# A change to a kernel

A Trainium2 kernel in Tile for eight cores. Each change is traced through the code before it is run; then its result is given, and at the end why.

## The inputs

From the reference program:

~~~python
D_MODEL = 1024
BATCH = 1
SEQ = 1024
DEPTH = 1
CHUNK = 64
SGU_CHUNK = 128
SGU_WIDTH = D_MODEL // 2
SGU_GROUPS = 4
SGU_GROUP_DIM = SGU_WIDTH // SGU_GROUPS
MLSTM_WIDTH = D_MODEL // 2
MLSTM_HEADS = 4
MLSTM_V_DIM = MLSTM_WIDTH // MLSTM_HEADS
MLSTM_QK_DIM = MLSTM_V_DIM // 2
QK_TOTAL = MLSTM_HEADS * MLSTM_QK_DIM
CONV_WIDTH = 4
MIX_WIDTH = SGU_WIDTH + MLSTM_WIDTH
IN_WIDTH = 2 * SGU_WIDTH + 2 * QK_TOTAL + 2 * MLSTM_WIDTH + 2 * MLSTM_HEADS
D_FF = ((8 * D_MODEL // 3 + 127) // 128) * 128
EPS = 1e-6
kernel_name = "hybrid_sgu_mlstm_macaron_block"
_drawn_inputs = setup_float32
def setup_float32(seed: int = 0) -> dict:
    key = jax.random.key(0)
    ks = jax.random.split(key, 24)
    def nrm(k, shape, scale):
        return jax.random.normal(k, shape, jnp.float32) * scale
    return {
        "x": nrm(ks[0], (BATCH, SEQ, D_MODEL), 1.0),
        "ffn1_norm": 1.0 + nrm(ks[1], (DEPTH, D_MODEL), 0.02),
        "ffn1_w_gate": nrm(ks[2], (DEPTH, D_MODEL, D_FF), D_MODEL ** -0.5),
        "ffn1_w_up": nrm(ks[3], (DEPTH, D_MODEL, D_FF), D_MODEL ** -0.5),
        "ffn1_w_down": nrm(ks[4], (DEPTH, D_FF, D_MODEL), D_FF ** -0.5),
        "mix_norm": 1.0 + nrm(ks[5], (DEPTH, D_MODEL), 0.02),
        "w_in": nrm(ks[6], (DEPTH, D_MODEL, IN_WIDTH), D_MODEL ** -0.5),
        "sgu_ln_g": 1.0 + nrm(ks[7], (DEPTH, SGU_WIDTH), 0.02),
        "sgu_ln_b": nrm(ks[8], (DEPTH, SGU_WIDTH), 0.02),
        "sgu_w": nrm(ks[9], (DEPTH, SGU_GROUPS, SGU_CHUNK, SGU_CHUNK), SGU_CHUNK ** -0.5),
        "sgu_b": 1.0 + nrm(ks[10], (DEPTH, SGU_GROUPS, SGU_CHUNK), 0.1),
        "conv_w": nrm(ks[11], (DEPTH, CONV_WIDTH, 2 * QK_TOTAL), CONV_WIDTH ** -0.5),
        "conv_b": nrm(ks[12], (DEPTH, 2 * QK_TOTAL), 0.02),
        "igate_b": nrm(ks[13], (DEPTH, MLSTM_HEADS), 0.1),
        "fgate_b": jnp.linspace(3.0, 6.0, MLSTM_HEADS, dtype=jnp.float32)[None, :]
                    + nrm(ks[14], (DEPTH, MLSTM_HEADS), 0.1),
        "mh_norm": 1.0 + nrm(ks[15], (DEPTH, MLSTM_WIDTH), 0.02),
        "w_out": nrm(ks[16], (DEPTH, MIX_WIDTH, D_MODEL), MIX_WIDTH ** -0.5),
        "ffn2_norm": 1.0 + nrm(ks[17], (DEPTH, D_MODEL), 0.02),
        "ffn2_w_gate": nrm(ks[18], (DEPTH, D_MODEL, D_FF), D_MODEL ** -0.5),
        "ffn2_w_up": nrm(ks[19], (DEPTH, D_MODEL, D_FF), D_MODEL ** -0.5),
        "ffn2_w_down": nrm(ks[20], (DEPTH, D_FF, D_MODEL), D_FF ** -0.5),
        "final_norm": 1.0 + nrm(ks[21], (D_MODEL,), 0.02),
    }
def setup_float32(seed=0):
    import zlib
    import numpy as np
    out = dict(_drawn_inputs(seed))
    spreads = {}
    factors = {'ffn1_norm': 5.295,
     'mix_norm': 3.153,
     'sgu_ln_g': 89.904,
     'sgu_ln_b': 94.918,
     'conv_b': 37.14,
     'igate_b': 200.0,
     'mh_norm': 200.0,
     'ffn2_norm': 36.043,
     'final_norm': 20.845,
     'sgu_b': 14.236}
    for name, (base, spread) in spreads.items():
        noise = np.random.default_rng([zlib.crc32(name.encode()), seed]).standard_normal(out[name].shape)
        drawn = base * np.exp(spread * noise) if base else spread * noise
        out[name] = __import__('jax').numpy.asarray(drawn.astype(out[name].dtype))
    for name, factor in factors.items():
        out[name] = (out[name] * factor).astype(out[name].dtype)
    return out
def setup_inputs():
    return {k: jnp.asarray(v).astype(jnp.bfloat16) for k, v in setup_float32(0).items()}
~~~

## The kernel

This version passes the check below. Parts that the changes do not touch are left out, as marked.

~~~python
import numpy as np
import ml_dtypes
from concourse import mybir, bass
from concourse.libnrt import (
    get_dma_mask_from_physical,
    PhysicalAddress,
    logical_to_physical_core_id,
)
BF = mybir.dt.bfloat16
F32 = mybir.dt.float32
ALU = mybir.AluOpType
ACTF = mybir.ActivationFunctionType
AX = mybir.AxisListType
POOL = mybir.EngineType.Pool
EPS = 1e-6
NT = 11
def input_shard_spec():
    s = {}
    for f in ("ffn1", "ffn2"):
        s[f + "_w_gate"] = (None, None, "hbm")
        s[f + "_w_up"] = (None, None, "hbm")
        s[f + "_w_down"] = (None, "hbm", None)
    s["x"] = (None, ("core_a", "core_b"), None)
    return s
def _peer(arm, r):
    lg = arm.logical - arm.logical % 8 + r
    ph = logical_to_physical_core_id(lg, arm.node_id_4)
    pa = PhysicalAddress.from_phys(ph, node_id=arm.node_id_4)
    return pa, get_dma_mask_from_physical(arm.pa.phys, ph)
def kernel(tc, ins, outs):
    nc = tc.nc
    out = outs[0]
    def after(inst, other, why):
        tc.add_manual_dep(
            inst.ins,
            other.ins.name,
            mybir.DependencyInfo(
                mybir.DependencyClass.Sync, mybir.DependencyReason.DATA
            ),
            reason=why,
        )
    bfn = ml_dtypes.bfloat16
# ... lines 43 to 56 left out
    e4_np = np.concatenate(
        [np.eye(4, dtype=np.float32), np.ones((4, 128), np.float32)], axis=1
    )
    nsel_np = np.zeros((4, 6, 128), np.float32)
    for h in range(4):
        nsel_np[h, h, :] = -1.0
        nsel_np[h, 4 + h // 2, 64 * (h % 2) : 64 * (h % 2) + 64] = -1.0
    cb_d = nc.inline_tensor(cb_np, name="cbd")
    idf_d = nc.inline_tensor(np.eye(4, dtype=np.float32), name="idfd")
    tab_d = nc.inline_tensor(tab_np, name="tabd")
    e4_d = nc.inline_tensor(e4_np, name="e4d")
    nsel_d = nc.inline_tensor(nsel_np.reshape(4, 768).astype(bfn), name="nseld")
    with tc.sbuf_pool(name="sb", bufs=1) as pool, tc.psum_pool(
        name="ps", bufs=8
    ) as psum:
        def T(shape, dt, name, tag=None, bufs=1):
            if tag:
                return pool.tile(shape, dt, name=name, tag=tag, bufs=bufs)
            return pool.tile(shape, dt, name=name)
        cnt = [0]
        def PS(dt=F32):
            cnt[0] += 1
            n = "p%d" % cnt[0]
            if dt == F32:
                return psum.tile([128, 512], F32, name=n, tag="ps")
            return psum.tile([128, 1024], BF, name=n, tag="ps")
        xo = T([128, 1024], BF, "xo")
        xpp = T([128, 1024], BF, "xpp", "xpp")
        xT = T([128, 2, 8, 128], BF, "xT")
        cb = T([128, 384], BF, "cb")
        ident, negm, ones = cb[:, 0:128], cb[:, 128:256], cb[:, 256:384]
        idf = T([4, 4], F32, "idf")
        tab = T([128, 32], F32, "tab")
        e4 = T([4, 132], F32, "e4")
        nsel = T([4, 768], BF, "nsel")
        half = T([128, 8], F32, "half")
        wg_ = T([128, 8, 1408], BF, "wg_")
        wu_ = T([128, 8, 1408], BF, "wu_")
# ... lines 95 to 98 left out
        halo = T([128, 8, 12], BF, "halo")
        stg = T([128, 8, 8], F32, "stg")
        cst = T([128, 8, 258], BF, "cst")
        allx = T([128, 8, 1024], BF, "allx")
        wz = T([128, 512], BF, "wz")
        nc.vector.memset(wz[:], 0.0)
        nc.vector.memset(half[:], -0.5)
        nc.gpsimd.memset(allx[:, 0:3, :], 0.0)
        nc.vector.memset(allx[:, 3:8, :], 0.0)
        nc.sync.dma_start(out=cb[:], in_=cb_d[:, :])
        apid = nc.scalar.partition_id()
        pid = nc.sync.partition_id()
        hb = apid % 2
        wdma = []
        def wload(o, i, gate=None):
            d = nc.sync.dma_start(out=o, in_=i)
            if len(wdma) >= 2:
                after(d, wdma[-2], "pace")
            if gate is not None:
                after(d, gate, "gate")
            wdma.append(d)
            return d
        def bc(dst, src):
            nc.sync.dma_start(out=dst, in_=src.partition_broadcast(128))
        def gload(name, src):
            g = T([128, 1024], BF, name, "gbt", 2)
            bc(g[:], src)
            return g
        def strided(dst, src):
            nc.sync.dma_start(
                out=dst, in_=src.rearrange("(c p) -> p c", p=128),
                allow_slow_non_contiguous=True,
            )
        nc.scalar.dma_start(out=xo[:], in_=ins["x"][0, bass.ds(hb * 128, 128), :])
        g1 = gload("g1", ins["ffn1_norm"][0])
        nc.scalar.dma_start(out=xpp[:], in_=ins["x"][0, bass.ds(128 - hb * 128, 128), :])
        nc.scalar.preload_act_table(ACTF.Silu)
        sgw = T([128, 4, 128], BF, "sgw", "tW")
        cw = T([128, 4, 5], BF, "cw")
        lng = T([128, 4], BF, "lng")
        lnb = T([128, 512], BF, "lnb", "tE")
        bsb = T([128, 512], BF, "bsb", "tyb")
# ... lines 141 to 193 left out
        gm = gload("gm", ins["mix_norm"][0])
        WI = ins["w_in"][0]
        def win_load(c0, c1, gate=None):
            return wload(
                win[:, :, c0:c1], WI[:, c0:c1].rearrange("(k p) c -> p k c", p=128), gate
            )
        win_load(2560, 2568)
        for c0 in (1280, 1024, 1536, 1792, 512, 768, 0, 256, 2048, 2304):
            win_load(c0, c0 + 256)
        def wo(k, n):
            return (wg_ if n == 0 else wu_)[:, k, 640:1152]
        def wo_load(k0, n, gate=None):
            wload(
                (wg_ if n == 0 else wu_)[:, k0 : k0 + 4, 640:1152],
                ins["w_out"][0, k0 * 128 : (k0 + 4) * 128, n * 512 : n * 512 + 512].rearrange(
                    "(k p) c -> p k c", p=128
                ),
                gate,
            )
        sqj = T([128, 1024], BF, "sqj")
        def rstd_of(ss, n, name, eps=EPS):
            w = ss.shape[-1]
            v = T([128, w], F32, name + "v")
            nc.gpsimd.tensor_scalar(v[:], ss, 1.0 / n, eps, ALU.mult, ALU.add)
            r = T([128, w], F32, name + "r")
            nc.gpsimd.tensor_tensor(r[:], v[:], half[:, 0:w], ALU.pow)
            return r
        def norm_begin(name):
            return (
                T([128, 2], F32, name + "ss"),
                T([128, 1024], F32, name + "xg", "xg"),
                name,
            )
        def norm_half(st, xin, g, n):
            ss, xg, _ = st
            c = slice(n * 512, n * 512 + 512)
            nc.scalar.activation(sqj[:, c], xin[:, c], ACTF.Square, accum_out=ss[:, n : n + 1])
            nc.vector.tensor_tensor(xg[:, c], xin[:, c], g[:, c], ALU.mult)
        def norm_rstd(st):
            ss, xg, name = st
            v = T([128, 1], F32, name + "u")
            nc.gpsimd.tensor_scalar(v[:], ss[:, 0:1], ss[:, 1:2], 1024.0 * EPS, ALU.add, ALU.add)
            r = T([128, 1], F32, name + "r")
            nc.gpsimd.tensor_tensor(r[:], v[:], half[:, 0:1], ALU.pow)
            return r
        def warm(n):
            p = PS()
            for _ in range(n):
                nc.tensor.matmul(p[:], wz[:, 0:128], wz[:], start=True, stop=True)
        def norm_T(st, dst):
            ss, xg, name = st
            r = norm_rstd(st)
            xn = T([128, 1024], BF, name + "xn", "xn")
            for q in range(2):
                s = slice(q * 512, q * 512 + 512)
                nc.vector.tensor_scalar(xn[:, s], xg[:, s], r[:, 0:1], 32.0, ALU.mult, ALU.mult)
                pt = PS(BF)
                for k in range(4):
                    kk = q * 4 + k
                    nc.tensor.transpose(
                        pt[:, k * 128 : k * 128 + 128],
                        xn[:, kk * 128 : kk * 128 + 128],
                        ident,
                    )
                src = pt[:, 0:512].rearrange("p (k t) -> p k t", k=4)
                if q == 0:
                    nc.scalar.copy(dst[:, 0:4, :], src)
                else:
                    nc.vector.tensor_copy(dst[:, 4:8, :], src)
        NS = 4
        def ffn_mm(p, j, o, t0, t1):
            c = slice(j * 128, j * 128 + 128)
            for w, oo in ((wg_, 0), (wu_, 256)):
                for k in range(8):
                    nc.tensor.matmul(
                        p[:, oo + t0 * 128 : oo + t1 * 128].rearrange(
                            "p (b t) -> p b t", b=t1 - t0
                        ),
                        w[:, k, c],
                        xT[:, t0:t1, k, :],
                        start=(k == 0),
                        stop=(k == 7),
                    )
        def ffn_act(name, p, j):
            sg = pool.tile([128, 256], F32, name=name + "sg%d" % j, tag="sg", bufs=2)
            nc.scalar.activation(sg[:], p[:, 0:256], ACTF.Silu)
            nc.vector.tensor_tensor(hff[:, j, :], sg[:], p[:, 256:512], ALU.mult)
        def ffn_up(name):
            ps = []
            for j in range(NS):
                p = PS()
                ffn_mm(p, j, 0, 0, 1)
                ps.append(p)
            for j in range(NS):
                ffn_mm(ps[j], j, 0, 1, 2)
                ffn_act(name, ps[j], j)
            for j in range(NS, NT):
                p = PS()
                ffn_mm(p, j, 0, 0, 2)
                ffn_act(name, p, j)
        def ffn_down(b, n):
            p = PS()
            for k in range(NT):
                nc.tensor.matmul(
                    p[:],
                    hff[:, k, b * 128 : b * 128 + 128],
                    wd_[:, k, n * 512 : n * 512 + 512],
                    start=(k == 0),
                    stop=(k == NT - 1),
                )
            return p
        shared = [recvP[:], halo[:], stg[:], cst[:], allx[:], xT[:, 1, :, :]]
        with tc.manual_schedule(engines={mybir.EngineType.PE, mybir.EngineType.Activation, mybir.EngineType.DVE, POOL}), tc.collective(replica_groups=[list(range(8))], shared_outs=shared, sems=10) as cc:
            s = cc.sems
            def pair_send(dst, src, sem):
                for arm in tc.SwitchCoreId([POOL], n=128):
                    cc.remote_dma(
                        dst, src, remote_sem=sem, pid=arm.pa.pnc ^ 1,
                        routing_id=arm.pa.rid, dma_engine_mask=0xFFFF,
                    )
                return cc.wait_inc(sem, 16, acquire=[dst])
            def ffn(name, resid, sems, dst, nst, g, xr):
                ffn_up(name)
                sp = T([128, 1024], BF, name + "sp", "xpp")
                for n in range(2):
                    c = slice(n * 512, n * 512 + 512)
                    p = ffn_down(1, n)
                    nc.vector.tensor_copy(sp[:, n * 512 : n * 512 + 256], p[:, 0:256])
                    nc.scalar.copy(sp[:, n * 512 + 256 : n * 512 + 512], p[:, 256:512])
                    w = pair_send(recvP[:, c], sp[:, c], sems[n])
                for n in range(2):
                    c = slice(n * 512, n * 512 + 512)
                    p = ffn_down(0, n)
                    nc.vector.scalar_tensor_tensor(
                        xr[:, c], recvP[:, c], 0.5, resid[:, c], ALU.mult, ALU.add
                    )
                    nc.vector.scalar_tensor_tensor(
                        dst[:, c], p[:], 0.5, xr[:, c], ALU.mult, ALU.add
                    )
                    norm_half(nst, dst, g, n)
                return w
            sta = norm_begin("n1a")
            for n in range(2):
                norm_half(sta, xo, g1, n)
            norm_T(sta, xT[:, 0, :, :])
            stb = norm_begin("n1b")
            for n in range(2):
                norm_half(stb, xpp, g1, n)
            norm_T(stb, xT[:, 1, :, :])
            diag = T([128, 4, 5, 128], BF, "diag")
            for c in range(4):
                nc.gpsimd.tensor_tensor(
# ... lines 346 to 357 left out
            v1 = T([128, 4, 129], BF, "v1")
            nc.gpsimd.memset(v1[:, :, 128:129], 1.0)
            hred = T([128, 4, 3], F32, "hred")
            wT = T([128, 4, 128], BF, "wT")
            Q = T([128, 512], F32, "Q")
            rsf = T([128, 4, 8], F32, "rsf")
            nc.gpsimd.tensor_copy(rsf[:], tab[:, 24:32].unsqueeze(1).to_broadcast([128, 4, 8]))
            x1 = T([128, 1024], F32, "x1", "x1")
            st2 = norm_begin("n2")
            xr1 = T([128, 1024], F32, "xr1", "xr")
            ffn("f1", xo, s[0:2], x1, st2, gm, xr1)
            nc.scalar.preload_act_table(ACTF.Softplus)
            wo_load(0, 0)
            wo_load(4, 0)
            g2 = gload("g2", ins["ffn2_norm"][0])
            pw = PS(BF)
            for g in range(4):
                nc.tensor.transpose(pw[:, g * 128 : g * 128 + 128], sgw[:, g, :], ident)
            nc.scalar.copy(wT[:], pw[:, 0:512].rearrange("p (g t) -> p g t", g=4))
            nc.gpsimd.memset(wT[64:128, :, 0:64], 0.0)
            pq = PS()
            for g in range(4):
                nc.tensor.matmul(
                    pq[:, g * 128 : g * 128 + 128], lnb[:, g * 128 : g * 128 + 128],
                    wT[:, g, :], start=True, stop=True,
                )
            warm(10)
            hT = T([128, 8, 128], BF, "hT")
            norm_T(st2, hT)
            pg = PS()
# ... lines 388 to 438 left out
            )
            w_stat = cc.wait_inc(s[3], inc, acquire=[stg[:]])
            wo_load(0, 1, w_stat)
            wo_load(4, 1, w_stat)
# ... lines 443 to 445 left out
            nc.scalar.activation(wge[:], wgt[:], ACTF.Exp)
            def tokmm(c0):
                p = PS()
                for k in range(8):
                    nc.tensor.matmul(
                        p[:], hT[:, k, :], win[:, k, c0 : c0 + 512],
                        start=(k == 0), stop=(k == 7),
                    )
                return p
            nc.vector.tensor_tensor(Q[:], pq[:], bsb[:], ALU.add)
            pvm = tokmm(1536)
            nc.vector.tensor_copy(v1[:, :, 0:128], pvm[:].rearrange("p (h v) -> p h v", h=4))
            hsel = T([128, 12, 8], F32, "hsel")
            nc.vector.tensor_tensor(
                hsel[:], halo[:].rearrange("p r c -> p c r"),
# ... lines 461 to 463 left out
                hred[:], hsel[:].rearrange("p (k t) r -> p k t r", k=4), AX.X, ALU.add
            )
            nc.vector.tensor_copy(qkr[:, :, 1:4], hred[:])
            q2 = T([128, 4, 128], BF, "q2")
            pcs_ = {}
            def conv(hf):
                pc = PS()
                for c in range(2):
                    ch = hf * 2 + c
                    nc.tensor.matmul(
                        pc[:, c * 128 : c * 128 + 128], diag[:, ch, 4, :], ones,
                        start=True, stop=False,
                    )
                    for j in (3, 2, 1, 0):
                        nc.tensor.matmul(
                            pc[:, c * 128 : c * 128 + 128], diag[:, ch, j, :],
                            qkr[:, ch, 1 + j : 129 + j], start=False, stop=(j == 0),
                        )
                pcs_[hf] = pc
            def conv_act(hf):
                pc = pcs_[hf]
                th = T([128, 256], F32, "th%d" % hf)
                nc.scalar.activation(th[:], pc[:, 0:256], ACTF.Tanh, scale=0.5)
                nc.vector.scalar_tensor_tensor(
                    q2[:, hf * 2 : hf * 2 + 2, :].rearrange("p c t -> p (c t)"),
                    th[:], 1.0, pc[:, 0:256], ALU.add, ALU.mult,
                )
            pu = PS()
            def u_mm(c):
                for k in range(8):
                    nc.tensor.matmul(
                        pu[:, c * 128 : c * 128 + 128], win[:, k, c * 128 : c * 128 + 128],
                        hT[:, k, :], start=(k == 0), stop=(k == 7),
                    )
            conv(1)
            conv(0)
            u_mm(0)
            conv_act(1)
            k2 = q2[:, 2:4, :]
            pkt = PS(BF)
            for c in range(2):
                nc.tensor.transpose(pkt[:, c * 128 : c * 128 + 128], k2[:, c, :], ident)
            kw = T([128, 4, 64], BF, "kw")
            nc.vector.scalar_tensor_tensor(
                kw[:], pkt[:, 0:256].rearrange("p (h d) -> p h d", h=4), 1.0 / 32,
                wge[:].unsqueeze(2).to_broadcast([128, 4, 64]), ALU.mult, ALU.mult,
            )
            u_mm(1)
            C = T([128, 2, 129], BF, "C")
            pcs = [PS(), PS()]
            for p_ in range(2):
                nc.tensor.matmul(
                    pcs[p_][:, 0:258], kw[:, 2 * p_ : 2 * p_ + 2, :].rearrange("p h d -> p (h d)"),
                    v1[:, 2 * p_ : 2 * p_ + 2, :].rearrange("p h v -> p (h v)"),
                    start=True, stop=True,
                )
            nc.vector.tensor_copy(C[0:64, 0, :], pcs[0][0:64, 0:129])
            nc.scalar.copy(C[0:64, 1, :], pcs[1][0:64, 0:129])
            nc.vector.tensor_copy(C[64:128, 0, :], pcs[0][64:128, 129:258])
            nc.scalar.copy(C[64:128, 1, :], pcs[1][64:128, 129:258])
            inc = cc.remote_dma_broadcast_einops(
                cst[:], C[:].rearrange("p a v -> p (a v)"), remote_sem=s[4],
                repeat="R p c -> S p R c",
            )
            w_state = cc.wait_inc(s[4], inc, acquire=[cst[:]])
            conv_act(0)
            lt, ng = tab[:, 8:16], tab[:, 16:24]
            def bh(a):
                return a.unsqueeze(1).to_broadcast([128, 4, 8])
# ... lines 533 to 571 left out
            nc.vector.scalar_tensor_tensor(fle[:], bcol, -1.0, mt[:], ALU.mult, ALU.subtract)
            Mt = T([4, 128], BF, "Mt")
            nc.vector.tensor_scalar(Mt[:], Mb[:], mpc[:, 0:1], None, ALU.max)
            alr = T([128, 2, 8], F32, "alr")
            nc.scalar.activation(alr[:], t3r[:], ACTF.Exp)
            fl_ = T([128, 4], F32, "fl_")
            nc.scalar.activation(fl_[:], fle[:], ACTF.Exp)
            pv = tokmm(512)
            pe_ = PS()
            for h in range(4):
                c = slice(h * 128, h * 128 + 128)
                nc.tensor.matmul(pe_[:, c], nsel[:, c], Mt[:], start=True, stop=False)
                nc.tensor.matmul(pe_[:, c], ident, negm, start=False, stop=True)
            ps2 = PS()
            for p_ in range(2):
                c = slice(p_ * 128, p_ * 128 + 128)
                nc.tensor.matmul(
                    ps2[:, c], nsel[:, 512 + p_ * 128 : 640 + p_ * 128], Mt[:], start=True, stop=True
                )
            pss = [PS(), PS()]
            for hh in range(2):
# ... lines 593 to 595 left out
                        pss[hh][:, p_ * 128 : p_ * 128 + 128], k2[lo : lo + 64, p_, :],
                        q2[lo : lo + 64, p_, :], start=True, stop=True,
                    )
            dg = T([128, 2, 7, 128], BF, "dg")
            for p_ in range(2):
                for r in range(7):
                    nc.vector.tensor_scalar(dg[:, p_, r, :], ident, alr[:, p_, r : r + 1], None, ALU.mult)
            E = T([128, 512], BF, "E", "tE")
# ... lines 604 to 610 left out
            W = T([128, 512], BF, "W", "tW")
            E_ = E[:].rearrange("p (a b t) -> p a b t", a=2, b=2)
            W_ = W[:].rearrange("p (a b t) -> p a b t", a=2, b=2)
# ... lines 614 to 622 left out
            )
            u_mm(2)
            u_mm(3)
            gv = T([128, 512], F32, "gv", "gv")
            nc.scalar.activation(gv[:], pv[:], ACTF.Gelu_apprx_tanh)
            bst = T([128, 6], F32, "bst")
            nc.vector.bn_stats(bst[:], gv[:])
            mv = T([128, 2], F32, "mv")
            nc.vector.bn_aggr(mv[:], bst[:])
            lr = rstd_of(mv[:, 1:2], 1.0, "ln")
            pcmb = PS()
            for p_ in range(2):
                for r in range(7):
                    nc.tensor.matmul(
                        pcmb[:, p_ * 129 : p_ * 129 + 129], dg[:, p_, r, :],
                        cst[:, r, p_ * 129 : p_ * 129 + 129], start=(r == 0), stop=(r == 6),
                    )
            Cs = T([128, 2, 129], BF, "Cs")
            nc.vector.tensor_copy(Cs[:], pcmb[:, 0:258].rearrange("p (a v) -> p a v", a=2))
            po_ = tokmm(2048)
            to = T([128, 512], F32, "to", "to2")
            nc.scalar.activation(to[:], po_[:], ACTF.Tanh, scale=0.5)
            uT = T([128, 512], BF, "uT")
            nc.scalar.activation(uT[:], pu[:], ACTF.Gelu_apprx_tanh)
            pn = [PS(), PS()]
            def pnh(h):
                return pn[h % 2][:, (h // 2) * 129 : (h // 2) * 129 + 129]
# ... lines 650 to 657 left out
                        pnh(h), q2s[lo : lo + 64, p_, :], Cs[lo : lo + 64, p_, :],
                        start=False, stop=True,
                    )
            Gt = to
            nc.vector.scalar_tensor_tensor(Gt[:], to[:], 1.0, mhh[:], ALU.add, ALU.mult)
            vn = T([128, 512], BF, "vn", "tmhn")
            nc.vector.tensor_scalar(vn[:], gv[:], mv[:, 0:1], lr[:, 0:1], ALU.subtract, ALU.mult)
            pP = PS()
            for g in range(4):
                c = slice(g * 128, g * 128 + 128)
# ... lines 668 to 698 left out
            nc.gpsimd.tensor_tensor(rs_[:], D2[:], half[:, 0:4], ALU.pow)
            yT = T([128, 8, 128], BF, "yT")
            mx = T([128, 512], F32, "mx", "gv")
            for g in range(2):
                c = slice(g * 128, g * 128 + 128)
                nc.vector.scalar_tensor_tensor(
                    mx[:, c], pP[:, c], lngf[:, g : g + 1], Q[:, c], ALU.mult, ALU.add
                )
            yb = T([128, 512], BF, "yb", "tyb")
            for h in range(4):
                c = slice(h * 128, h * 128 + 128)
                rsc = rs_[:, (h % 2) * 2 + h // 2 : (h % 2) * 2 + h // 2 + 1]
                if h < 2:
                    nc.vector.tensor_scalar(yb[:, c], nG[:, h, :], rsc, None, ALU.mult)
                else:
                    nc.scalar.mul(yb[:, c], nG[:, h, :], rsc)
            for g in range(2, 4):
                c = slice(g * 128, g * 128 + 128)
                nc.vector.scalar_tensor_tensor(
                    mx[:, c], pP[:, c], lngf[:, g : g + 1], Q[:, c], ALU.mult, ALU.add
                )
            nc.vector.tensor_tensor(
                yT[:, 0:4, :].rearrange("p g t -> p (g t)"), mx[:], uT[:], ALU.mult
            )
            warm(4)
            pyt = PS(BF)
            for h in range(4):
                c = slice(h * 128, h * 128 + 128)
                nc.tensor.transpose(pyt[:, c], yb[:, c], ident)
            nc.scalar.copy(yT[:, 4:6, :].rearrange("p g t -> p (g t)"), pyt[:, 0:256])
            nc.vector.tensor_copy(yT[:, 6:8, :].rearrange("p g t -> p (g t)"), pyt[:, 256:512])
            x2 = T([128, 1024], F32, "x2", "xr")
            st3 = norm_begin("n3")
            pw_o = [PS(), PS()]
            for n in range(2):
                for k in range(8):
                    nc.tensor.matmul(
                        pw_o[n][:], yT[:, k, :], wo(k, n), start=(k == 0), stop=(k == 7)
                    )
            for n in range(2):
                c = slice(n * 512, n * 512 + 512)
# ... lines 740 to 744 left out
            ffn_w("ffn2", {0: w_state, 1: w_state, 2: w_x, 3: w_x, 4: w_x, 5: w_x, 6: w_x})
            gf = gload("gf", ins["final_norm"][:])
            x3f = T([128, 1024], F32, "x3f", "x1")
            stf = norm_begin("nf")
            ffn("f2", x2, s[6:8], x3f, stf, gf, x2)
            rf = norm_rstd(stf)
            y = T([128, 1024], BF, "y", "xn")
            for n in range(2):
                c = slice(n * 512, n * 512 + 512)
                nc.vector.tensor_scalar(y[:, c], stf[1][:, c], rf[:, 0:1], 32.0, ALU.mult, ALU.mult)
            for arm in tc.SwitchCoreId([POOL], n=512):
                me = arm.logical % 8
                pa, mask = _peer(arm, 0)
                cc.remote_dma(
                    allx[:, me, :], y[:], remote_sem=s[8 if me < 4 else 9], pid=pa.pnc,
                    routing_id=pa.rid, dma_engine_mask=mask,
                )
                if me == 0:
                    cc.wait_inc(s[8], 64, acquire=[allx[:, 0:4, :]])
                    cc.wait_inc(s[9], 32, acquire=[allx[:, 4:8, :]])
        for h in range(2):
            nc.sync.dma_start(
                out=out[0, h * 512 : h * 512 + 512].rearrange("(r p) f -> p r f", r=4),
                in_=allx[:, h * 4 : h * 4 + 4], cond=(pid == 0), cond_hint=True,
            )
~~~

## The check

Each version is built for the chip and then run in the instruction-level simulator with its race detector on. The run must end, and the outputs must be finite and agree with the reference within bounds. A version can fail by a data race, a semaphore race, a deadlock, NaN or inf, wrong values, a read of memory that it has not written, or a refusal by the build. The simulator fills memory that was never written with NaN and refuses most reads of bytes that still belong to an earlier tile. Tile gives a tile its slot at its first write; tiles of one tag take their slots in the order in which the code first writes them, while other ready work may be reordered; a deadlock over slots is found when the kernel is built. The race detector takes semaphore waits and drains, with what follows from them, as order. Queue order serves between TensorE's matmuls and transposes, except in the row-tile case below; on another engine it does not order a compute instruction's write after an earlier compute instruction's read, whatever the distance. It also counts as data races, when nothing orders them, two engines on one PSUM bank and 32-partition quadrant, reads included; two matmuls from different row tiles of one tiling mode into one bank and quadrant; and two Pool instructions in which different Q7 cores both read or both write the same 16 partitions, the cores being counted from each operand's start partition. A wait on an engine's compute instruction covers its earlier compute instructions. Most reads of SBUF or PSUM bytes last written under another tensor's name are refused, padding included.

## Change 1, to the kernel above

~~~diff
--- before.py
+++ after.py
@@ -57,15 +57,15 @@
     e4_np = np.concatenate(
         [np.eye(4, dtype=np.float32), np.ones((4, 128), np.float32)], axis=1
     )
-    nsel_np = np.zeros((4, 6, 128), np.float32)
+    nsel_np = np.zeros((4, 3, 128), np.float32)
+    nsel_np[:, 0, :] = -1.0
     for h in range(4):
-        nsel_np[h, h, :] = -1.0
-        nsel_np[h, 4 + h // 2, 64 * (h % 2) : 64 * (h % 2) + 64] = -1.0
+        nsel_np[h, 1 + h // 2, 64 * (h % 2) : 64 * (h % 2) + 64] = -1.0
     cb_d = nc.inline_tensor(cb_np, name="cbd")
     idf_d = nc.inline_tensor(np.eye(4, dtype=np.float32), name="idfd")
     tab_d = nc.inline_tensor(tab_np, name="tabd")
     e4_d = nc.inline_tensor(e4_np, name="e4d")
-    nsel_d = nc.inline_tensor(nsel_np.reshape(4, 768).astype(bfn), name="nseld")
+    nsel_d = nc.inline_tensor(nsel_np.reshape(4, 384).astype(bfn), name="nseld")
     with tc.sbuf_pool(name="sb", bufs=1) as pool, tc.psum_pool(
         name="ps", bufs=8
     ) as psum:
@@ -88,7 +88,7 @@
         idf = T([4, 4], F32, "idf")
         tab = T([128, 32], F32, "tab")
         e4 = T([4, 132], F32, "e4")
-        nsel = T([4, 768], BF, "nsel")
+        nsel = T([4, 384], BF, "nsel")
         half = T([128, 8], F32, "half")
         wg_ = T([128, 8, 1408], BF, "wg_")
         wu_ = T([128, 8, 1408], BF, "wu_")
@@ -99,16 +99,15 @@
         halo = T([128, 8, 12], BF, "halo")
         stg = T([128, 8, 8], F32, "stg")
         cst = T([128, 8, 258], BF, "cst")
-        allx = T([128, 8, 1024], BF, "allx")
+        allx = T([128, 7, 1026], BF, "allx")
         wz = T([128, 512], BF, "wz")
         nc.vector.memset(wz[:], 0.0)
         nc.vector.memset(half[:], -0.5)
         nc.gpsimd.memset(allx[:, 0:3, :], 0.0)
-        nc.vector.memset(allx[:, 3:8, :], 0.0)
+        nc.vector.memset(allx[:, 3:7, :], 0.0)
         nc.sync.dma_start(out=cb[:], in_=cb_d[:, :])
-        apid = nc.scalar.partition_id()
         pid = nc.sync.partition_id()
-        hb = apid % 2
+        hb = pid % 2
         wdma = []
         def wload(o, i, gate=None):
             d = nc.sync.dma_start(out=o, in_=i)
@@ -129,10 +128,10 @@
                 out=dst, in_=src.rearrange("(c p) -> p c", p=128),
                 allow_slow_non_contiguous=True,
             )
-        nc.scalar.dma_start(out=xo[:], in_=ins["x"][0, bass.ds(hb * 128, 128), :])
+        nc.scalar.preload_act_table(ACTF.Silu)
+        nc.sync.dma_start(out=xo[:], in_=ins["x"][0, bass.ds(hb * 128, 128), :])
         g1 = gload("g1", ins["ffn1_norm"][0])
-        nc.scalar.dma_start(out=xpp[:], in_=ins["x"][0, bass.ds(128 - hb * 128, 128), :])
-        nc.scalar.preload_act_table(ACTF.Silu)
+        nc.sync.dma_start(out=xpp[:], in_=ins["x"][0, bass.ds(128 - hb * 128, 128), :])
         sgw = T([128, 4, 128], BF, "sgw", "tW")
         cw = T([128, 4, 5], BF, "cw")
         lng = T([128, 4], BF, "lng")
@@ -218,10 +217,10 @@
             r = T([128, w], F32, name + "r")
             nc.gpsimd.tensor_tensor(r[:], v[:], half[:, 0:w], ALU.pow)
             return r
-        def norm_begin(name):
+        def norm_begin(name, xg=None):
             return (
                 T([128, 2], F32, name + "ss"),
-                T([128, 1024], F32, name + "xg", "xg"),
+                T([128, 1024], F32, name + "xg", "xg", 1) if xg is None else xg,
                 name,
             )
         def norm_half(st, xin, g, n):
@@ -260,7 +259,6 @@
                     nc.scalar.copy(dst[:, 0:4, :], src)
                 else:
                     nc.vector.tensor_copy(dst[:, 4:8, :], src)
-        NS = 4
         def ffn_mm(p, j, o, t0, t1):
             c = slice(j * 128, j * 128 + 128)
             for w, oo in ((wg_, 0), (wu_, 256)):
@@ -278,12 +276,14 @@
             sg = pool.tile([128, 256], F32, name=name + "sg%d" % j, tag="sg", bufs=2)
             nc.scalar.activation(sg[:], p[:, 0:256], ACTF.Silu)
             nc.vector.tensor_tensor(hff[:, j, :], sg[:], p[:, 256:512], ALU.mult)
-        def ffn_up(name):
+        def ffn_up(name, NS, hook=None):
             ps = []
             for j in range(NS):
                 p = PS()
                 ffn_mm(p, j, 0, 0, 1)
                 ps.append(p)
+            if hook:
+                hook()
             for j in range(NS):
                 ffn_mm(ps[j], j, 0, 1, 2)
                 ffn_act(name, ps[j], j)
@@ -303,7 +303,7 @@
                 )
             return p
         shared = [recvP[:], halo[:], stg[:], cst[:], allx[:], xT[:, 1, :, :]]
-        with tc.manual_schedule(engines={mybir.EngineType.PE, mybir.EngineType.Activation, mybir.EngineType.DVE, POOL}), tc.collective(replica_groups=[list(range(8))], shared_outs=shared, sems=10) as cc:
+        with tc.manual_schedule(engines={mybir.EngineType.PE, mybir.EngineType.Activation, mybir.EngineType.DVE, POOL}), tc.collective(replica_groups=[list(range(8))], shared_outs=shared, sems=12) as cc:
             s = cc.sems
             def pair_send(dst, src, sem):
                 for arm in tc.SwitchCoreId([POOL], n=128):
@@ -312,14 +312,15 @@
                         routing_id=arm.pa.rid, dma_engine_mask=0xFFFF,
                     )
                 return cc.wait_inc(sem, 16, acquire=[dst])
-            def ffn(name, resid, sems, dst, nst, g, xr):
-                ffn_up(name)
+            def ffn(name, resid, sems, dst, nst, g, xr, NS, hook=None, mid=None, post=None):
+                ffn_up(name, NS, hook)
+                if mid:
+                    mid()
                 sp = T([128, 1024], BF, name + "sp", "xpp")
                 for n in range(2):
                     c = slice(n * 512, n * 512 + 512)
                     p = ffn_down(1, n)
-                    nc.vector.tensor_copy(sp[:, n * 512 : n * 512 + 256], p[:, 0:256])
-                    nc.scalar.copy(sp[:, n * 512 + 256 : n * 512 + 512], p[:, 256:512])
+                    nc.scalar.copy(sp[:, c], p[:])
                     w = pair_send(recvP[:, c], sp[:, c], sems[n])
                 for n in range(2):
                     c = slice(n * 512, n * 512 + 512)
@@ -331,6 +332,8 @@
                         dst[:, c], p[:], 0.5, xr[:, c], ALU.mult, ALU.add
                     )
                     norm_half(nst, dst, g, n)
+                    if post:
+                        post(n)
                 return w
             sta = norm_begin("n1a")
             for n in range(2):
@@ -339,7 +342,6 @@
             stb = norm_begin("n1b")
             for n in range(2):
                 norm_half(stb, xpp, g1, n)
-            norm_T(stb, xT[:, 1, :, :])
             diag = T([128, 4, 5, 128], BF, "diag")
             for c in range(4):
                 nc.gpsimd.tensor_tensor(
@@ -358,6 +360,11 @@
             v1 = T([128, 4, 129], BF, "v1")
             nc.gpsimd.memset(v1[:, :, 128:129], 1.0)
             hred = T([128, 4, 3], F32, "hred")
+            negm4 = T([128, 512], BF, "negm4")
+            nc.gpsimd.tensor_copy(
+                negm4[:].rearrange("p (h t) -> p h t", h=4),
+                negm.unsqueeze(1).to_broadcast([128, 4, 128]),
+            )
             wT = T([128, 4, 128], BF, "wT")
             Q = T([128, 512], F32, "Q")
             rsf = T([128, 4, 8], F32, "rsf")
@@ -365,23 +372,18 @@
             x1 = T([128, 1024], F32, "x1", "x1")
             st2 = norm_begin("n2")
             xr1 = T([128, 1024], F32, "xr1", "xr")
-            ffn("f1", xo, s[0:2], x1, st2, gm, xr1)
+            def sgu_consts():
+                pw = PS(BF)
+                for g in range(4):
+                    nc.tensor.transpose(pw[:, g * 128 : g * 128 + 128], sgw[:, g, :], ident)
+                nc.scalar.copy(wT[:], pw[:, 0:512].rearrange("p (g t) -> p g t", g=4))
+                nc.gpsimd.memset(wT[64:128, :, 0:64], 0.0)
+            ffn("f1", xo, s[0:2], x1, st2, gm, xr1, 2, lambda: norm_T(stb, xT[:, 1, :, :]), sgu_consts)
+            warm(11)
             nc.scalar.preload_act_table(ACTF.Softplus)
             wo_load(0, 0)
             wo_load(4, 0)
             g2 = gload("g2", ins["ffn2_norm"][0])
-            pw = PS(BF)
-            for g in range(4):
-                nc.tensor.transpose(pw[:, g * 128 : g * 128 + 128], sgw[:, g, :], ident)
-            nc.scalar.copy(wT[:], pw[:, 0:512].rearrange("p (g t) -> p g t", g=4))
-            nc.gpsimd.memset(wT[64:128, :, 0:64], 0.0)
-            pq = PS()
-            for g in range(4):
-                nc.tensor.matmul(
-                    pq[:, g * 128 : g * 128 + 128], lnb[:, g * 128 : g * 128 + 128],
-                    wT[:, g, :], start=True, stop=True,
-                )
-            warm(10)
             hT = T([128, 8, 128], BF, "hT")
             norm_T(st2, hT)
             pg = PS()
@@ -452,9 +454,7 @@
                         start=(k == 0), stop=(k == 7),
                     )
                 return p
-            nc.vector.tensor_tensor(Q[:], pq[:], bsb[:], ALU.add)
             pvm = tokmm(1536)
-            nc.vector.tensor_copy(v1[:, :, 0:128], pvm[:].rearrange("p (h v) -> p h v", h=4))
             hsel = T([128, 12, 8], F32, "hsel")
             nc.vector.tensor_tensor(
                 hsel[:], halo[:].rearrange("p r c -> p c r"),
@@ -464,6 +464,7 @@
                 hred[:], hsel[:].rearrange("p (k t) r -> p k t r", k=4), AX.X, ALU.add
             )
             nc.vector.tensor_copy(qkr[:, :, 1:4], hred[:])
+            nc.vector.tensor_copy(v1[:, :, 0:128], pvm[:].rearrange("p (h v) -> p h v", h=4))
             q2 = T([128, 4, 128], BF, "q2")
             pcs_ = {}
             def conv(hf):
@@ -498,35 +499,6 @@
             conv(1)
             conv(0)
             u_mm(0)
-            conv_act(1)
-            k2 = q2[:, 2:4, :]
-            pkt = PS(BF)
-            for c in range(2):
-                nc.tensor.transpose(pkt[:, c * 128 : c * 128 + 128], k2[:, c, :], ident)
-            kw = T([128, 4, 64], BF, "kw")
-            nc.vector.scalar_tensor_tensor(
-                kw[:], pkt[:, 0:256].rearrange("p (h d) -> p h d", h=4), 1.0 / 32,
-                wge[:].unsqueeze(2).to_broadcast([128, 4, 64]), ALU.mult, ALU.mult,
-            )
-            u_mm(1)
-            C = T([128, 2, 129], BF, "C")
-            pcs = [PS(), PS()]
-            for p_ in range(2):
-                nc.tensor.matmul(
-                    pcs[p_][:, 0:258], kw[:, 2 * p_ : 2 * p_ + 2, :].rearrange("p h d -> p (h d)"),
-                    v1[:, 2 * p_ : 2 * p_ + 2, :].rearrange("p h v -> p (h v)"),
-                    start=True, stop=True,
-                )
-            nc.vector.tensor_copy(C[0:64, 0, :], pcs[0][0:64, 0:129])
-            nc.scalar.copy(C[0:64, 1, :], pcs[1][0:64, 0:129])
-            nc.vector.tensor_copy(C[64:128, 0, :], pcs[0][64:128, 129:258])
-            nc.scalar.copy(C[64:128, 1, :], pcs[1][64:128, 129:258])
-            inc = cc.remote_dma_broadcast_einops(
-                cst[:], C[:].rearrange("p a v -> p (a v)"), remote_sem=s[4],
-                repeat="R p c -> S p R c",
-            )
-            w_state = cc.wait_inc(s[4], inc, acquire=[cst[:]])
-            conv_act(0)
             lt, ng = tab[:, 8:16], tab[:, 16:24]
             def bh(a):
                 return a.unsqueeze(1).to_broadcast([128, 4, 8])
@@ -572,21 +544,54 @@
             nc.vector.scalar_tensor_tensor(fle[:], bcol, -1.0, mt[:], ALU.mult, ALU.subtract)
             Mt = T([4, 128], BF, "Mt")
             nc.vector.tensor_scalar(Mt[:], Mb[:], mpc[:, 0:1], None, ALU.max)
+            Mt4 = T([4, 4, 128], BF, "Mt4")
+            nc.vector.tensor_tensor(
+                Mt4[:], Mt[:].unsqueeze(1).to_broadcast([4, 4, 128]),
+                e4[:, 0:4].unsqueeze(2).to_broadcast([4, 4, 128]), ALU.mult,
+            )
             alr = T([128, 2, 8], F32, "alr")
             nc.scalar.activation(alr[:], t3r[:], ACTF.Exp)
             fl_ = T([128, 4], F32, "fl_")
             nc.scalar.activation(fl_[:], fle[:], ACTF.Exp)
-            pv = tokmm(512)
+            conv_act(1)
+            k2 = q2[:, 2:4, :]
+            pkt = PS(BF)
+            for c in range(2):
+                nc.tensor.transpose(pkt[:, c * 128 : c * 128 + 128], k2[:, c, :], ident)
+            kw = T([128, 4, 64], BF, "kw")
+            nc.vector.scalar_tensor_tensor(
+                kw[:], pkt[:, 0:256].rearrange("p (h d) -> p h d", h=4), 1.0 / 32,
+                wge[:].unsqueeze(2).to_broadcast([128, 4, 64]), ALU.mult, ALU.mult,
+            )
+            u_mm(1)
+            C = T([128, 2, 129], BF, "C")
+            pcs = [PS(), PS()]
+            for p_ in range(2):
+                nc.tensor.matmul(
+                    pcs[p_][:, 0:258], kw[:, 2 * p_ : 2 * p_ + 2, :].rearrange("p h d -> p (h d)"),
+                    v1[:, 2 * p_ : 2 * p_ + 2, :].rearrange("p h v -> p (h v)"),
+                    start=True, stop=True,
+                )
+            nc.vector.tensor_copy(C[0:64, 0, :], pcs[0][0:64, 0:129])
+            nc.scalar.copy(C[0:64, 1, :], pcs[1][0:64, 0:129])
+            nc.vector.tensor_copy(C[64:128, 0, :], pcs[0][64:128, 129:258])
+            nc.scalar.copy(C[64:128, 1, :], pcs[1][64:128, 129:258])
+            inc = cc.remote_dma_broadcast_einops(
+                cst[:], C[:].rearrange("p a v -> p (a v)"), remote_sem=s[4],
+                repeat="R p c -> S p R c",
+            )
+            w_state = cc.wait_inc(s[4], inc, acquire=[cst[:]])
+            conv_act(0)
             pe_ = PS()
-            for h in range(4):
-                c = slice(h * 128, h * 128 + 128)
-                nc.tensor.matmul(pe_[:, c], nsel[:, c], Mt[:], start=True, stop=False)
-                nc.tensor.matmul(pe_[:, c], ident, negm, start=False, stop=True)
+            nc.tensor.matmul(pe_[:], ident, negm4[:], start=True, stop=False)
+            nc.tensor.matmul(
+                pe_[:], nsel[:, 0:128], Mt4[:].rearrange("p h t -> p (h t)"), start=False, stop=True
+            )
             ps2 = PS()
             for p_ in range(2):
                 c = slice(p_ * 128, p_ * 128 + 128)
                 nc.tensor.matmul(
-                    ps2[:, c], nsel[:, 512 + p_ * 128 : 640 + p_ * 128], Mt[:], start=True, stop=True
+                    ps2[:, c], nsel[:, 128 + p_ * 128 : 256 + p_ * 128], Mt[:], start=True, stop=True
                 )
             pss = [PS(), PS()]
             for hh in range(2):
@@ -596,6 +601,7 @@
                         pss[hh][:, p_ * 128 : p_ * 128 + 128], k2[lo : lo + 64, p_, :],
                         q2[lo : lo + 64, p_, :], start=True, stop=True,
                     )
+            pv = tokmm(512)
             dg = T([128, 2, 7, 128], BF, "dg")
             for p_ in range(2):
                 for r in range(7):
@@ -623,13 +629,29 @@
             )
             u_mm(2)
             u_mm(3)
+            po_ = tokmm(2048)
             gv = T([128, 512], F32, "gv", "gv")
             nc.scalar.activation(gv[:], pv[:], ACTF.Gelu_apprx_tanh)
+            to = T([128, 512], F32, "to", "to2")
+            nc.scalar.activation(to[:], po_[:], ACTF.Tanh, scale=0.5)
+            uT = T([128, 512], BF, "uT")
+            nc.scalar.activation(uT[:], pu[:], ACTF.Gelu_apprx_tanh)
             bst = T([128, 6], F32, "bst")
             nc.vector.bn_stats(bst[:], gv[:])
             mv = T([128, 2], F32, "mv")
             nc.vector.bn_aggr(mv[:], bst[:])
             lr = rstd_of(mv[:, 1:2], 1.0, "ln")
+            Gt = to
+            nc.vector.scalar_tensor_tensor(Gt[:], to[:], 1.0, mhh[:], ALU.add, ALU.mult)
+            vn = T([128, 512], BF, "vn", "tmhn")
+            nc.vector.tensor_scalar(vn[:], gv[:], mv[:, 0:1], lr[:, 0:1], ALU.subtract, ALU.mult)
+            pq = PS()
+            for g in range(4):
+                nc.tensor.matmul(
+                    pq[:, g * 128 : g * 128 + 128], lnb[:, g * 128 : g * 128 + 128],
+                    wT[:, g, :], start=True, stop=True,
+                )
+            nc.vector.tensor_tensor(Q[:], pq[:], bsb[:], ALU.add)
             pcmb = PS()
             for p_ in range(2):
                 for r in range(7):
@@ -639,11 +661,6 @@
                     )
             Cs = T([128, 2, 129], BF, "Cs")
             nc.vector.tensor_copy(Cs[:], pcmb[:, 0:258].rearrange("p (a v) -> p a v", a=2))
-            po_ = tokmm(2048)
-            to = T([128, 512], F32, "to", "to2")
-            nc.scalar.activation(to[:], po_[:], ACTF.Tanh, scale=0.5)
-            uT = T([128, 512], BF, "uT")
-            nc.scalar.activation(uT[:], pu[:], ACTF.Gelu_apprx_tanh)
             pn = [PS(), PS()]
             def pnh(h):
                 return pn[h % 2][:, (h // 2) * 129 : (h // 2) * 129 + 129]
@@ -658,10 +675,6 @@
                         pnh(h), q2s[lo : lo + 64, p_, :], Cs[lo : lo + 64, p_, :],
                         start=False, stop=True,
                     )
-            Gt = to
-            nc.vector.scalar_tensor_tensor(Gt[:], to[:], 1.0, mhh[:], ALU.add, ALU.mult)
-            vn = T([128, 512], BF, "vn", "tmhn")
-            nc.vector.tensor_scalar(vn[:], gv[:], mv[:, 0:1], lr[:, 0:1], ALU.subtract, ALU.mult)
             pP = PS()
             for g in range(4):
                 c = slice(g * 128, g * 128 + 128)
@@ -699,11 +712,18 @@
             nc.gpsimd.tensor_tensor(rs_[:], D2[:], half[:, 0:4], ALU.pow)
             yT = T([128, 8, 128], BF, "yT")
             mx = T([128, 512], F32, "mx", "gv")
-            for g in range(2):
+            for g in range(4):
                 c = slice(g * 128, g * 128 + 128)
                 nc.vector.scalar_tensor_tensor(
                     mx[:, c], pP[:, c], lngf[:, g : g + 1], Q[:, c], ALU.mult, ALU.add
                 )
+            nc.vector.tensor_tensor(
+                yT[:, 0:4, :].rearrange("p g t -> p (g t)"), mx[:], uT[:], ALU.mult
+            )
+            pw_o = [PS(), PS()]
+            for n in range(2):
+                for k in range(4):
+                    nc.tensor.matmul(pw_o[n][:], yT[:, k, :], wo(k, n), start=(k == 0), stop=False)
             yb = T([128, 512], BF, "yb", "tyb")
             for h in range(4):
                 c = slice(h * 128, h * 128 + 128)
@@ -712,28 +732,18 @@
                     nc.vector.tensor_scalar(yb[:, c], nG[:, h, :], rsc, None, ALU.mult)
                 else:
                     nc.scalar.mul(yb[:, c], nG[:, h, :], rsc)
-            for g in range(2, 4):
-                c = slice(g * 128, g * 128 + 128)
-                nc.vector.scalar_tensor_tensor(
-                    mx[:, c], pP[:, c], lngf[:, g : g + 1], Q[:, c], ALU.mult, ALU.add
-                )
-            nc.vector.tensor_tensor(
-                yT[:, 0:4, :].rearrange("p g t -> p (g t)"), mx[:], uT[:], ALU.mult
-            )
-            warm(4)
-            pyt = PS(BF)
+            pyt = [PS(BF), PS(BF)]
             for h in range(4):
-                c = slice(h * 128, h * 128 + 128)
-                nc.tensor.transpose(pyt[:, c], yb[:, c], ident)
-            nc.scalar.copy(yT[:, 4:6, :].rearrange("p g t -> p (g t)"), pyt[:, 0:256])
-            nc.vector.tensor_copy(yT[:, 6:8, :].rearrange("p g t -> p (g t)"), pyt[:, 256:512])
+                c = slice((h % 2) * 128, (h % 2) * 128 + 128)
+                nc.tensor.transpose(pyt[h // 2][:, c], yb[:, h * 128 : h * 128 + 128], ident)
+            nc.vector.tensor_copy(yT[:, 4:6, :].rearrange("p g t -> p (g t)"), pyt[0][:, 0:256])
+            nc.scalar.copy(yT[:, 6:8, :].rearrange("p g t -> p (g t)"), pyt[1][:, 0:256])
             x2 = T([128, 1024], F32, "x2", "xr")
             st3 = norm_begin("n3")
-            pw_o = [PS(), PS()]
             for n in range(2):
-                for k in range(8):
-                    nc.tensor.matmul(
-                        pw_o[n][:], yT[:, k, :], wo(k, n), start=(k == 0), stop=(k == 7)
+                for k in range(4, 8):
+                    nc.tensor.matmul(
+                        pw_o[n][:], yT[:, k, :], wo(k, n), start=False, stop=(k == 7)
                     )
             for n in range(2):
                 c = slice(n * 512, n * 512 + 512)
@@ -745,25 +755,39 @@
             ffn_w("ffn2", {0: w_state, 1: w_state, 2: w_x, 3: w_x, 4: w_x, 5: w_x, 6: w_x})
             gf = gload("gf", ins["final_norm"][:])
             x3f = T([128, 1024], F32, "x3f", "x1")
-            stf = norm_begin("nf")
-            ffn("f2", x2, s[6:8], x3f, stf, gf, x2)
-            rf = norm_rstd(stf)
-            y = T([128, 1024], BF, "y", "xn")
-            for n in range(2):
+            U16 = mybir.dt.uint16
+            y = T([128, 1026], BF, "y")
+            stf = norm_begin("nf", y)
+            def gather(c0, c1, sems):
+                for arm in tc.SwitchCoreId([POOL], n=512):
+                    me = arm.logical % 8
+                    if me > 0:
+                        pa, mask = _peer(arm, 0)
+                        cc.remote_dma(
+                            allx[:, me - 1, c0:c1].bitcast(U16), y[:, c0:c1].bitcast(U16), remote_sem=sems[0 if me < 4 else 1],
+                            pid=pa.pnc, routing_id=pa.rid, dma_engine_mask=mask,
+                        )
+                    else:
+                        cc.wait_inc(sems[0], 48, acquire=[allx[:, 0:3, c0:c1]])
+                        cc.wait_inc(sems[1], 32, acquire=[allx[:, 3:7, c0:c1]])
+            def tail(n):
                 c = slice(n * 512, n * 512 + 512)
-                nc.vector.tensor_scalar(y[:, c], stf[1][:, c], rf[:, 0:1], 32.0, ALU.mult, ALU.mult)
-            for arm in tc.SwitchCoreId([POOL], n=512):
-                me = arm.logical % 8
-                pa, mask = _peer(arm, 0)
-                cc.remote_dma(
-                    allx[:, me, :], y[:], remote_sem=s[8 if me < 4 else 9], pid=pa.pnc,
-                    routing_id=pa.rid, dma_engine_mask=mask,
-                )
-                if me == 0:
-                    cc.wait_inc(s[8], 64, acquire=[allx[:, 0:4, :]])
-                    cc.wait_inc(s[9], 32, acquire=[allx[:, 4:8, :]])
-        for h in range(2):
-            nc.sync.dma_start(
-                out=out[0, h * 512 : h * 512 + 512].rearrange("(r p) f -> p r f", r=4),
-                in_=allx[:, h * 4 : h * 4 + 4], cond=(pid == 0), cond_hint=True,
-            )
+                if n == 0:
+                    gather(0, 512, s[8:10])
+                else:
+                    ss = stf[0]
+                    v = T([128, 1], F32, "fu")
+                    nc.gpsimd.tensor_scalar(v[:], ss[:, 0:1], ss[:, 1:2], 1024.0 * EPS, ALU.add, ALU.add)
+                    nc.gpsimd.tensor_tensor(y[:, 1024:1026].bitcast(F32), v[:], half[:, 0:1], ALU.pow)
+                    gather(512, 1026, s[10:12])
+            ffn("f2", x2, s[6:8], x3f, stf, gf, x2, 4, None, None, tail)
+            def blk(b):
+                t = y if b == 0 else allx[:, b - 1, :]
+                r = t[:, 1024:1026].bitcast(F32)
+                nc.vector.tensor_scalar(t[:, 0:1024], t[:, 0:1024], r, 32.0, ALU.mult, ALU.mult)
+                nc.sync.dma_start(
+                    out=out[0, b * 128 : b * 128 + 128, :], in_=t[:, 0:1024],
+                    cond=(pid == 0), cond_hint=True,
+                )
+            for b in range(8):
+                blk(b)
~~~

### Trace

1. Inventory, in the diff's order.
   - `nsel` shrinks from [4,768] to [4,384]: a -1 block and two pair blocks.
   - `allx` becomes [128,7,1026]; the second memset covers 3:7.
   - The `x` loads move to sync, with `hb` from `pid`.
   - `norm_begin` may take a given `xg`.
   - `ffn_up`/`ffn` gain `NS`, `hook`, `mid`, `post`; `sp` is copied by ACT alone; `sems=12`.
   - `norm_T(stb)` goes into the f1 hook and the `wT` build into `mid`; `negm4` is new; `warm(11)`.
   - `pq` and its add into `Q` move after `vn`; the `v1` copy moves after `hred`.
   - `conv_act`, `kw`, `C` and the state broadcast move below the gate algebra.
   - `Mt4` is new; `pe_` becomes two wide matmuls.
   - `pv`, `po_`, `to`, `uT`, `Gt`, `vn` are reordered.
   - `pw_o` is split by k; `pyt` becomes two tiles.
   - The tail sends unnormalised `y` plus rstd in two halves (s[8:10], s[10:12]); `blk` scales and stores.

2. `nsel`. `pe_` gets `ident`^T @ `negm4`, the mask repeated four times, then `nsel[:,0:128]`^T @ `Mt4`. `Mt4[p,h,t] = Mt[p,t]*e4[p,h]`, and `e4[:,0:4]` is the identity, so the sum over four partitions gives -Mt[h,t] in block h. That is the old value. `start=True` covers all 512 columns first and the second matmul accumulates. The pair blocks sit at 128 and 256, and `128 + p_*128` finds them.

3. `x` loads. Both the register and the DMA are on sync. `xpp` starts at 128-hb*128 as before. The ACT preload touches no data.

4. f1 hook. Does the single `xg` slot deadlock? Around the hook the first writes are n1a, n1b, n2. `norm_T(sta)` precedes the stb halves. `norm_T(stb)` runs in the hook, before the `norm_half` of n2 that follows `ffn_down(0)`. Each release therefore comes before the next write. PSUM: two `ps` tiles plus two transposes out of 8. `xT[:,1]` is written in the hook before `ffn_mm(ps[j], j, 0, 1, 2)` reads it; the earlier passes use block 0 only.

5. `mid`. `sgw` (tag tW) is read here, well before `W` takes that slot. `wT` is written by ACT, then its corner is zeroed by Pool, a tracked write after write. `nc.scalar.copy(sp[:, c], p[:])` is a legal PSUM read for ACT and covers all of `sp` before `pair_send`.

6. `lnb` has tag `tE` with one buffer, and so has `E`. `pq` used to read `lnb` long before `E`; now it comes after. `E`'s first write must wait for the release of `lnb`, which needs the four `pq` matmuls. Is there a cycle? In between PE issues `u_mm(2)`, `u_mm(3)`, `tokmm(2048)`, then `pq`. Those need `win`, `hT`, `wT`, `lnb` and PSUM slots; none reads `E` or `W`.

7. The PSUM count at `pq` with `E` held back: `pu`, `pe_`, `ps2`, `pss[0]`, `pss[1]`, `pv`, `po_` are seven, and `pq` is the eighth of `bufs=8`. `pkt`, both `pcs`, both conv tiles and `pvm` have their readers ahead of `E` on ACT and DVE. So `pq` can get a slot, its matmuls run, `lnb` is released, `E` is written, and `pe_` and the rest follow. One more tile held across `E` would close a cycle. The gate block's tiles are partly left out; of those seen, `t3r`, `fle`, `Mb`, `bcol` are consumed before `conv_act(1)`. The `E` lines are left out too. The margin is zero, but nothing printed exceeds it.

8. The gate block now runs with `pc1`, `pc0`, `pu` live, against `pu` alone before: five slots remain for any left-out PSUM tiles. `conv_act(1)` frees one, then `pkt` comes (consumed by `kw`), then two `pcs`. No excess can be shown here.

9. Other tags. `bsb` (tyb) is read by the `Q` add before `yb`. `gv` is read by `vn` before `mx` is written. `vn` (tmhn) and `to` (to2) move up only past printed code and the `pn` matmul lines. `Gt` needs `to` and `mhh`; `to` is written just above. `uT` reads `pu` after `u_mm(3)`.

10. `v1` copy: moved behind `hred`, still ahead of the `pcs` matmuls. `kw` needs `wge`, which is written earlier. `w_state` is still defined before `ffn_w` uses it.

11. `pw_o` split: k 0..3 read `yT[:,0:4]`, written just above; k 4..7 read `yT[:,4:8]`, from `pyt`. `start` is set once per bank, and the transposes go to other banks, so their clearing of has_written bits (the Trainium skill, PSUM page, gives it as per bank and quadrant) does not touch the sums. Live: `pP`, two `pw_o`, two `pyt`, and at most `pn`: seven.

12. Gather counts. Old: s[8] 64 for senders 0..3, s[9] 32 for senders 4..7. So the near senders give 16 each and the far four 8 each, consistent with `_peer`'s mask. New: senders 1..3 give 48; 4..7 still give 32. Each half has its own pair, so 12 semaphores, each waited once; no wait can be met by the other half.

13. Can core 0's Pool wait in the first `gather` stall others? Both `pair_send`s are issued before `ffn_down(0, n)`, and nobody needs core 0 after them. Senders do not wait on it. No cycle.

14. Bytes. `y[:,0:512]` and `y[:,512:1024]` are written by `norm_half`; 1024:1026 by the Pool pow through an fp32 view at byte 2048. Rows of 2052 bytes keep fp32 alignment. Each send follows the write of its half. `allx` is zeroed over all 1026 columns, so on other cores `r` is 0 and the products are finite. The uint16 view keeps fp32 halves from being taken as bf16 numbers.

15. `blk` multiplies in place. For b=0 on cores 1..7, DVE overwrites `y` while the remote DMA may still read it. The send is a traced read of `y` inside the same context, and Tile orders a later write behind a DMA read by its semaphores; the Trainium skill does not say how a remote DMA's local completion is seen. On core 0 the arm's acquires cover 0:3 and 3:7 over both column ranges, before the DVE reads. Exact in-place overlap puts each port's read and write at the same addresses, unlike the shifted overlap which the VectorE page of the Trainium skill warns of.

16. Values: x*g rounded to bf16, then times rstd*32 and rounded again, costs about one more bf16 rounding. Row block b comes from core b: `allx[:, b-1]` matches `me - 1`.

17. Space: `y` +2052, `allx` -2020, `negm4` +1024, `Mt4` +1024, `nsel` -768, about 1.3 KiB net; the large tiles come nowhere near 208 KiB.

18. Weighing. No certain fault was found. The riskiest change is `pq` reading `lnb` after `E`, closed by the count of eight in step 7; next is the in-place write of `y` in step 15. A deadlock over slots is the most likely failure if a left-out tile stays live. The forecast is a pass.

Verdict before the run: it passes the check (chance of passing: 64 in 100).

### Result

The version passed the check.

## Why change 1 passed

A near version produced NaN or inf:

~~~text
concourse.bass_interp.WorkerFailure: Worker process crashed during simulation: 6 (exit code 1)
Worker 6 raised bass_rust.NonfiniteError: y_1439 has 1 nan elements, 0.0015199416342412452%
~~~

From that version to this one:

~~~diff
--- before.py
+++ after.py
@@ -756,4 +756,5 @@
             gf = gload("gf", ins["final_norm"][:])
             x3f = T([128, 1024], F32, "x3f", "x1")
+            U16 = mybir.dt.uint16
             y = T([128, 1026], BF, "y")
             stf = norm_begin("nf", y)
@@ -764,5 +765,5 @@
                         pa, mask = _peer(arm, 0)
                         cc.remote_dma(
-                            allx[:, me - 1, c0:c1], y[:, c0:c1], remote_sem=sems[0 if me < 4 else 1],
+                            allx[:, me - 1, c0:c1].bitcast(U16), y[:, c0:c1].bitcast(U16), remote_sem=sems[0 if me < 4 else 1],
                             pid=pa.pnc, routing_id=pa.rid, dma_engine_mask=mask,
                         )
~~~

The riskiest spot is the second gather, where `y[:, 512:1026]` mixes bf16 products with a float32 rstd that `nc.gpsimd.tensor_tensor(y[:, 1024:1026].bitcast(F32), ...)` writes. Sent as bf16, each half of that float32 is checked as a number of its own. The upper half of a finite rstd stays finite, but the lower half holds arbitrary mantissa bits, and some patterns are a bf16 NaN.

The near version's message fits this. One element at 0.0015199416342412452% means 65792 elements, which is 128 x 514, exactly the slice `512:1026`. Worker 6 is a sender, and `y` is its source. Which element it was is not named; likely the lower half of one partition's rstd.

The two `.bitcast(U16)` views, the substance of the differing lines, move the same bytes as integers, which have no NaN. The receiver restores the number with `t[:, 1024:1026].bitcast(F32)`. The deciding rule, that the simulator tests a float operand for NaN by the dtype it is read as, is read from the message's count in bf16 elements and from the pass with the same bytes as uint16. Whether a plain copy on a chip would carry the near version's bytes unharmed is not run.

The trace in hindsight. Step 14 decided it: "The uint16 view keeps fp32 halves from being taken as bf16 numbers." Step 18 ranked other places as riskiest.

Step 13 is false in "core 0's Pool wait": `cc.wait_inc` here only declares a count and holds no engine, so later accesses to the acquired parts of `allx` wait.

Steps 7 and 8 rested on left-out gate, `E` and `W` lines, step 9 on left-out lines around `pn`, and step 17 on shapes not printed, such as `win`. The pass settles for the build the slots (`lnb` before `E`) and the space, and for the detector the in-place write of `y` after its send, left open in step 15. Recounted, eight banks in step 7 and seven in step 11 hold, and the items which step 17 lists sum to 1312 bytes. Its "nowhere near 208 KiB" does not hold for the whole pool: the printed tiles, with the extents sliced from `win`, `wd_`, `hff` and `recvP`, already come to about 200 KiB per partition, so the space was a close call that only the build settled.

To carry over. When a change packs a float32 into two columns of a bf16 tile and sends the tile, check the dtype of every operand that covers those columns: read as bf16, half of a finite float32 can be a NaN to the simulator.
